# A change to a kernel

A Trainium2 kernel in raw Bass. Each change is traced through the code before it is run; then its result is given, and at the end why.

## The inputs

From the reference program:

~~~python
D_MODEL = 1024
BATCH = 1
SEQ = 512
DEPTH = 1
CHUNK = 64
MIX_WIDTH = D_MODEL
CONV_W = MIX_WIDTH // 2
LRU_W = MIX_WIDTH - CONV_W
N_CONV_HEADS = 8
N_LRU_HEADS = 8
CONV_HD = CONV_W // N_CONV_HEADS
LRU_HD = LRU_W // N_LRU_HEADS
SHORT_CONV_K = 3
LRU_CONV_K = 4
LRU_C = 8.0
N_IN = 3 * CONV_W + 2 * LRU_W
PEER_HEADS = 8
PEER_TOPK = 16
N_KEYS = 128
N_EXPERTS = N_KEYS * N_KEYS
PEER_DK = 128
PEER_DK_HALF = PEER_DK // 2
PEER_BLOCK = 128
EPS = 1e-6
Q_BLOCK = 128
A_HEADS = 8
A_HEAD_DIM = 64
A_WIDTH = A_HEADS * A_HEAD_DIM
B_HEADS = 8
B_Q_RANK = 256
B_KV_RANK = 128
B_NOPE = 64
B_ROPE = 32
B_V_DIM = 64
B_WIDTH = B_HEADS * B_V_DIM
ROPE_BASE = 10000.0
FFN_HIDDEN = 2816
NORM_EPS = 1e-6
NEG_INF = -1e30
IN_SIZES = (A_WIDTH, A_WIDTH, A_WIDTH, A_HEADS, B_Q_RANK, B_KV_RANK, B_ROPE, D_MODEL, D_MODEL)
IN_WIDTH = 3 * A_WIDTH + A_HEADS + B_Q_RANK + B_KV_RANK + B_ROPE + 2 * D_MODEL
_drawn_inputs = setup_inputs
def setup_inputs(seed=0):
    out = dict(first_inputs(seed))
    for name, value in second_inputs(seed + 1).items():
        if name != "x":
            out[name + "_2"] = value
    return out
def setup_inputs(seed=0):
    import zlib
    import numpy as np
    out = dict(_drawn_inputs(seed))
    spreads = {}
    factors = {'norm1_g': 4.772,
     'conv_b_b': 2.77,
     'b_r': 8.0,
     'b_i': 8.0,
     'gn_a': 8.0,
     'gn_b': 8.0,
     'norm2_g': 6.252,
     'norm_mix_g_2': 3.368,
     'q_a_norm_g_2': 8.0,
     'kv_a_norm_g_2': 8.0,
     'b_gate_2': 8.0,
     'norm_ffn_g_2': 6.956}
    for name, (base, spread) in spreads.items():
        noise = np.random.default_rng([zlib.crc32(name.encode()), seed]).standard_normal(out[name].shape)
        drawn = base * np.exp(spread * noise) if base else spread * noise
        out[name] = __import__('jax').numpy.asarray(drawn.astype(out[name].dtype))
    for name, factor in factors.items():
        out[name] = (out[name] * factor).astype(out[name].dtype)
    return out
~~~

## The kernel

This version passes the check below. Parts that the changes do not touch are left out, as marked.

~~~python
import math
from contextlib import ExitStack
import numpy as np
import concourse.bass as bass
from concourse import mybir
F32 = mybir.dt.float32
F32R = mybir.dt.float32r
I32 = mybir.dt.int32
U32 = mybir.dt.uint32
ALU = mybir.AluOpType
ACT = mybir.ActivationFunctionType
AX_X = mybir.AxisListType.X
P = 128
T = 512
D = 1024
KD = D // P
TB = T // P
EPS = 1e-6
NEG = -1e30
BLOCK = KD * P
HEADS = 8
# ... lines 22 to 24 left out
N_KEYS = 128
# ... lines 26 to 31 left out
TOK = 16
# ... lines 33 to 37 left out
FFN_TILES = 22
ATT_SCALE_A = HEAD_DIM ** -0.5
MASKED = 3 * ROPE + TB
# ... lines 41 to 43 left out
SPLIT = 3
# ... lines 45 to 47 left out
ROWS_AT = 256
TOGETHER = 2
HEAD_SUMS = 16
# ... lines 51 to 76 left out
class Signal:
    def __init__(self, sem, step, values, counting):
        self.sem, self.step, self.count, self.values, self.counting = sem, step, 0, values, counting
    def inc(self, key):
        self.count += self.step
        if self.counting:
            assert key not in self.values, key
            self.values[key] = self.count
        assert self.values[key] == self.count, key
        return self.sem, self.step
# ... lines 87 to 89 left out
        return key in self.values
    def also(self, key, of):
        self.values[key] = self.values[of]
    def now(self):
        return self.sem, self.count
class Banks:
    def __init__(self, tensors):
        self.tensors, self.order, self.at = tensors, [], {}
    def take(self, key):
        self.at[key] = len(self.order) % len(self.tensors)
        self.order.append(key)
        return self.tensors[self.at[key]]
# ... lines 102 to 104 left out
    def __getitem__(self, key):
        return self.tensors[self.at[key]]
def weight_plan():
    plan = [("w_in", i) for c in range(4) for i in (12 + c, 16 + c)]
    plan += [("w_in", i) for c in range(4) for i in (4 + c, 8 + c, c)]
    plan += [("w_out", i) for i in range(KD)] + [("w_q", i) for i in range(HEADS)]
# ... lines 111 to 122 left out
        plan += [("w_ffn_gate", f), ("w_ffn_up", f)]
    plan += [("w_ffn_down", m, c) for m in range(KD) for c in range(3)]
    return plan
MIX_ORDER = list(range(KEPT, N_GROUPS)) + list(range(KEPT))
PLAN = weight_plan()
BLOCK_AT = {name: n for n, name in enumerate(PLAN)}
# ... lines 129 to 134 stand in the diff
    name, i = PLAN[n][:2]
    if name == "w_ffn_down":
        c = PLAN[n][2] * BLOCK
        return a[name][i][:, c:c + block_width(n)]
    return a[name][i]
def build(nc, a, out_cols, values, counting):
    with ExitStack() as ctx:
# ... lines 142 to 151 left out
        hi_done = signal("weights_hi_done")
# ... lines 153 to 171 left out
        gate_stored = [signal(f"gate{i}_stored", 16) for i in range(4)]
# ... lines 173 to 180 left out
        banks = Banks([ctx.enter_context(nc.psum_tensor(f"bank{i}", [P, T], F32)) for i in range(N_BANKS)])
        stat_bank = ctx.enter_context(nc.psum_tensor("bank_stat", [P, T], F32))
# ... lines 183 to 196 left out
        ada = sb("ada", [P, 48])
        gain2 = sb("gain2", [P, KD])
        ada_sum = sb("ada_sum", [P, 48])
        h_hi = sb("h_hi", [P, KD, T], F32R)
        h_lo = sb("h_lo", [P, KD, T], F32R)
        square = sb("square", [P, 2, T])
        scaled = sb("scaled", [P, 2, T])
# ... lines 204 to 209 left out
        w_hi = [sb(f"weights_hi{i}", [P, BLOCK], F32R) for i in range(SPLIT)]
        w_lo = [sb(f"weights_lo{i}", [P, BLOCK], F32R) for i in range(SPLIT)]
# ... lines 212 to 236 left out
        y_hi = [h_hi[:, c, :] for c in range(4)] + [lru_hi[:, c, :] for c in range(4)]
        y_lo = [h_lo[:, c, :] for c in range(4)] + [lru_lo[:, c, :] for c in range(4)]
# ... lines 239 to 244 left out
        sums16 = sb("sums", [P, 4, TOPK, TOPK], F32, route)
# ... lines 246 to 356 left out
        def lo_done(n):
            return lo_pool[n] if n in POOL_LOW else lo_dve[n]
        def temporary(k):
            return ((scaled, square)[k // 2 % 2])[:, k % 2, :]
# ... lines 361 to 391 left out
        def hi_rows(h):
            return slice(64 * (h % 2), 64 * (h % 2) + 64)
# ... lines 394 to 396 left out
        block_over = {}
        ROUTED_AT = [[None] * HEADS + list(range(ROUTE_STEPS - HEADS))]
        for tb in range(1, TB):
# ... lines 400 to 403 left out
        for tb in range(SCATTERED, TB):
# ... lines 405 to 415 left out
        def tensor():
            M = nc.tensor
            def take(key):
                bank = banks.take(key)
                before = banks.before(key)
                for done in (act, dve):
                    if before in done:
                        M.wait_ge(*done[before])
                return bank
            def partial(key, bank, n, m_hi, m_lo, tiles, start, stop, ready=None):
                hi, lo = w_hi[n % SPLIT], w_lo[n % SPLIT]
                M.wait_ge(*hi_done[n])
                for i, (c, k) in enumerate(tiles):
# ... lines 429 to 433 left out
                M.wait_ge(*lo_done(n))
                for i, (c, k) in enumerate(tiles):
                    ins = M.matmul(bank[:], lo[:, c:c + P], m_hi[k], start=False, stop=stop and i == len(tiles) - 1)
                block_over[n] = key
                return ins
            def tiles_of(m, n=KD):
                return [m[:, k, :] for k in range(n)]
            def product(key, n, m_hi, m_lo, ready=None, order=range(KD), at=0):
                bank = take(key)
                tiles = [(at + k * P, k) for k in order]
                partial(key, bank, n, m_hi, m_lo, tiles, True, True, ready).then_inc(*pe.inc(key))
            def three(bank, w_h, w_l, m_h, m_l, start, stop):
# ... lines 446 to 462 stand in the diff
                ins.then_inc(*pe.inc(key))
            h_hi_tiles, h_lo_tiles = tiles_of(h_hi), tiles_of(h_lo)
            def h_ready(name):
                return lambda k: [act[name + "_hi", k], dve[name + "_lo", k]]
            def shift_row(half, js, at):
                for j in js:
                    b = ADA_ROWS[j]
                    M.wait_ge(*ada_landed[ada_slot(j)][j])
                    for n in range(2):
                        k = 2 * (b % 4) + n
                        ins = M.matmul(at[0:1, :], c_column[:, k:k + 1], ada_raw[ada_slot(j)][:, n * 512:n * 512 + 512],
                                       start=k == 0, stop=k == KD - 1)
                    ins.then_inc(*pe.inc(("ada", j)))
            def shift_columns(half):
                M.wait_ge(*act["ada_row", half])
                for q in range(4):
                    at = ROWS_AT + 4 * half + q
                    ins = M.matmul(stat_bank[:, at:at + 1], ada_row[0:1, half, q * P:(q + 1) * P], const("ones")[0:1, 0:1],
                                   start=True, stop=True)
                ins.then_inc(*pe.inc(("ada_columns", half)))
# ... lines 483 to 485 left out
            sums("x_sum", [x_parts[0]], 0)
            row = [take(("ada_row", half)) for half in range(2)]
# ... lines 488 to 490 left out
            spread("x_spread", 0)
            shift_row(0, rows[2:4], row[0])
            pe.also(("ada_row", 0), ("ada", rows[3]))
# ... lines 494 to 496 left out
            pe.also(("ada_row", 1), ("ada", rows[7]))
            shift_columns(1)
            ready = h_ready("h1")
            together = [take(("in", i)) for i in range(TOGETHER)]
            for k in range(KD):
                for done in ready(k):
                    M.wait_ge(*done)
                for i, bank in enumerate(together):
                    if k == 0:
                        M.wait_ge(*hi_done[i])
                    M.matmul(bank[:], w_hi[i][:, k * P:(k + 1) * P], h_lo[:, k, :], start=k == 0, stop=False)
                    M.matmul(bank[:], w_hi[i][:, k * P:(k + 1) * P], h_hi[:, k, :], start=False, stop=False)
            for i, bank in enumerate(together):
                M.wait_ge(*lo_done(i))
                for k in range(KD):
                    ins = M.matmul(bank[:], w_lo[i][:, k * P:(k + 1) * P], h_hi[:, k, :], start=False, stop=k == KD - 1)
                ins.then_inc(*pe.inc(("in", i)))
                block_over[i] = ("in", i)
            for i in range(TOGETHER, 8):
                product(("in", i), i, h_hi_tiles, h_lo_tiles)
            M.wait_ge(*gate_w_landed["gate_w"])
            for c in range(4):
                M.wait_ge(*dve["xc", c])
                for g in range(2):
                    bank = take(("gate", c, g))
                    M.matmul(bank[:], gate_w[:, g, c, :], xc[:, c, :], start=True, stop=True).then_inc(*pe.inc(("gate", c, g)))
            for i in range(8, 17):
                product(("in", i), i, h_hi_tiles, h_lo_tiles)
            def head_sums(tiles):
                for c in tiles:
                    M.wait_ge(*act["head_square", c])
                    sums(("head_sum", c), [square[:, c % 2, :]], HEAD_SUMS + 8 * c, groups=True)
            def head_spreads(tiles):
                for c in tiles:
                    M.wait_ge(*act["expanded", c])
                    spread(("head_spread", c), 0, expanded[c % 2])
            M.wait_ge(*act["x_root"])
            head_sums([4, 5, 6, 7])
            product(("in", 17), 17, h_hi_tiles, h_lo_tiles)
            head_spreads([4, 5, 6, 7])
            product(("in", 18), 18, h_hi_tiles, h_lo_tiles)
            M.wait_ge(*act["head_root", 4])
            head_sums([0, 1, 2])
            product(("in", 19), 19, h_hi_tiles, h_lo_tiles)
            def y_ready(c):
                return [act["y_hi", c], (pool if c % 2 else dve)["y_lo", c]]
            out_banks = [take(("out", k)) for k in range(2)]
            def out_tiles(tiles):
                for k, bank in enumerate(out_banks):
                    ins = partial(("out", k), bank, BLOCK_AT["w_out", k], y_hi, y_lo, [(c * P, c) for c in tiles],
                                  tiles[0] == 4, tiles[-1] == 3, y_ready if k == 0 else None)
                    if tiles[-1] == 3:
                        ins.then_inc(*pe.inc(("out", k)))
            head_spreads([0, 1, 2])
            out_tiles([4, 5, 6, 7])
            M.wait_ge(*act["head_root", 0])
            head_sums([3])
# ... lines 554 to 570 stand in the diff
                        M.wait_ge(*keys_landed["keys"])
                    for c in range(2):
                        bank = take(("score", h - 1, c))
                        for tb in range(TB):
                            ins = M.matmul(bank[:, tb * N_KEYS:(tb + 1) * N_KEYS],
                                           q_tile[64 * c:64 * c + 64, (h - 1) % 2, tb * P:(tb + 1) * P],
                                           keys[64 * c:64 * c + 64, h - 1, :], start=True, stop=True)
                        ins.then_inc(*pe.inc(("score", h - 1, c)))
            def hidden_product(j):
                product(("u", j), BLOCK_AT["expert_u", j], h_hi_tiles, h_lo_tiles)
            def turn_chosen(tb):
                bank = take(("turn", tb))
                M.wait_ge(*dve["routed", tb])
                for n in range(3):
                    ins = M.transpose(bank[:, n * P:(n + 1) * P], chosen[:, n, :], const("ident"))
                ins.then_inc(*pe.inc(("turn", tb)))
            def place(tb, quad):
                M.wait_ge(*dve["hot", tb, quad])
                hot, weights = one_hot[quad % N_HOT], hot_weight[quad % N_HOT]
                for half in range(2):
                    bank = take(("place", tb, quad, half))
                    for t in range(2):
                        ins = M.matmul(bank[:, 256 * t:256 * t + 256], hot[:, 2 * half + t, :],
                                       weights[:, 2 * half + t, :, :].rearrange("p h n -> p (h n)"), start=True, stop=True)
                    ins.then_inc(*pe.inc(("place", tb, quad, half)))
                pe.also(("place", tb, quad), ("place", tb, quad, 1))
# ... lines 597 to 602 left out
            for i, g in enumerate(MIX_ORDER):
# ... lines 604 to 607 left out
                for k in range(KD):
                    product(("v", g, k), BLOCK_AT["expert_v", g * KD + k], tiles_of(m_hi), tiles_of(m_lo),
                            (lambda n: [act["mix_hi", g, n], dve["mix_lo", g, n]]) if k == 0 else None)
            product("small", BLOCK_AT["w_small2", 0], h_hi_tiles, h_lo_tiles, h_ready("h3"))
            product(("latent", 0), BLOCK_AT["w_latent2", 0], h_hi_tiles, h_lo_tiles)
            for s, n in ((0, 0), (1, 1)):
# ... lines 614 to 618 left out
                sums(("x2_sum", s), [scaled[:, s, :], square[:, n, :]], 4 * s)
            product(("latent", 1), BLOCK_AT["w_latent2", 1], h_hi_tiles, h_lo_tiles)
            M.wait_ge(*dve["x2_both"])
            spread("h_scale", 8)
            product(("latent", 2), BLOCK_AT["w_latent2", 2], h_hi_tiles, h_lo_tiles)
# ... lines 624 to 626 left out
            sums("q_sum", [square[:, 0, :], square[:, 1, :]], 12)
            def latent_product(key, b, c, k, tile, start, stop):
                return three(banks[key][:], w_hi[b % SPLIT][:, c:c + P], w_lo[b % SPLIT][:, c:c + P],
                             latent_hi[tile], latent_lo[tile], start, stop)
            def queries(n):
                names = [("q_nope", p) for p in range(4)] if n == 0 else [("q_rope", 0), ("q_swap", 0), ("q_rope", 1), ("q_swap", 1)]
                b = BLOCK_AT["w_q_up", n]
                M.wait_ge(*hi_done[b])
                M.wait_ge(*lo_done(b))
                for key in names:
                    take(key)
                    at = key[1] if n == 0 else key[1] + (2 if key[0] == "q_swap" else 0)
                    for k in range(2):
                        ins = latent_product(key, b, k * 512 + at * P, k, k, k == 0, k == 1)
                    ins.then_inc(*pe.inc(key))
# ... lines 642 to 658 left out
            for n in range(4):
                b = BLOCK_AT["w_v2", n]
                M.wait_ge(*hi_done[b])
                M.wait_ge(*lo_done(b))
                for kk in range(2):
                    k = 2 * n + kk
                    for tb, bank in enumerate(taken):
                        w = slice(kk * 512, kk * 512 + 512)
                        t = slice(tb * P, tb * P + P)
                        ins = three(bank[:], h_hi[:, k, t], h_lo[:, k, t], w_hi[b % SPLIT][:, w], w_lo[b % SPLIT][:, w],
                                    k == 0, k == KD - 1)
                ins.then_inc(*pe.inc(("va_block", n)))
                block_over[b] = ("va_block", n)
            def keys_and_values(part):
                b = BLOCK_AT["w_kv_up", 0]
                M.wait_ge(*hi_done[b])
                M.wait_ge(*lo_done(b))
# ... lines 676 to 686 left out
            def gate_part(n, half):
                b = BLOCK_AT["w_gates2", n]
                hi, lo = w_hi[b % SPLIT], w_lo[b % SPLIT]
                if half == 0:
                    M.wait_ge(*hi_done[b])
# ... lines 692 to 698 left out
                if half == 1:
                    M.wait_ge(*lo_done(b))
                    for k in range(KD):
                        ins = M.matmul(stat_bank[:], lo[:, k * P:(k + 1) * P], h_hi[:, k, :], start=False, stop=k == KD - 1)
                    ins.then_inc(*pe.inc(("gates", n)))
                    block_over[b] = ("gates", n)
            def score(u):
# ... lines 706 to 724 left out
                for e, (bank, n, q) in enumerate(units):
                    M.matmul(bank[:, 0:n], query[:, h, q], key_hi[:, h, 0:n], start=False, stop=False)
                    if kind == 0:
                        M.matmul(bank[:, 0:n], pick_r[:, h:h + 1].broadcast_to([P, P]), bias_r[:, 0:n], start=False, stop=False)
                        ins = M.matmul(bank[:, n - P:n], ident_r[:], causal_r[:], start=False, stop=True)
                    else:
                        ins = M.matmul(bank[:, 0:n], q_rot(h)[0:MASKED, q], k_rot[0:MASKED, 0:n], start=False, stop=True)
                    ins.then_inc(*pe.inc(("att", u + e)))
            def turn(u):
# ... lines 734 to 736 left out
                for kb in range(i + 1):
                    ins = M.transpose(bank[:, kb * P:(kb + 1) * P], prob[u % 4][:, kb * P:(kb + 1) * P], const("ident"))
                ins.then_inc(*pe.inc(("att_turn", u)))
            def att_values(head_no):
# ... lines 741 to 747 left out
                for kb in range(TB):
                    blocks = slice(4 * kb, 3 * kb + TB)
# ... lines 750 to 752 left out
                    ins = M.matmul(bank[:, kb * P:T], lo, p_hi[:, blocks, :], start=False, stop=kb == TB - 1)
                ins.then_inc(*pe.inc(("att_values", head_no)))
# ... lines 755 to 763 left out
            for kind in range(2):
                for step in range(STEPS):
# ... lines 766 to 773 left out
                    if kind == 1 and step == STEPS - 3:
                        spread("final", 0)
# ... lines 776 to 792 left out
            for k in range(KD):
                product(("out2", k), BLOCK_AT["w_out2", k], tiles_of(merged_hi), tiles_of(merged_lo),
                        (lambda n: [act["merged_hi", n], dve["merged_lo", n]]) if k == 0 else None)
            for f in range(FFN_TILES):
                product(("ffn_gate", f), BLOCK_AT["w_ffn_gate", f], h_hi_tiles, h_lo_tiles, h_ready("h4") if f == 0 else None)
                if f == 0:
# ... lines 799 to 801 left out
                    sums("x3_sum", [scaled[:, 0, :], square[:, 1, :]], 0)
                product(("ffn_up", f), BLOCK_AT["w_ffn_up", f], h_hi_tiles, h_lo_tiles)
                if f == 0:
                    M.wait_ge(*dve["x3_rstd"])
                    spread("ffn_scale", 0)
            for m in range(KD):
                bank = take(("down", m))
                for c in range(3):
                    n = BLOCK_AT["w_ffn_down", m, c]
                    width = block_width(n) // P
                    ins = partial(("down", m, c), bank, n, tiles_of(f_hi, FFN_TILES), tiles_of(f_lo, FFN_TILES),
                                  [(t * P, 8 * c + t) for t in range(width)], c == 0, c == 2,
                                  (lambda f: [act["f_hi", f], dve["f_lo", f]]) if m == 0 else None)
                    ins.then_inc(*pe.inc(("down", m, c)))
# ... lines 816 to 818 left out
            sums("x4_sum", [scaled[:, 0, :], square[:, 1, :]], 0)
            M.wait_ge(*dve["x4_rstd"])
            spread("x4_spread", 0)
        def scalar():
            S = nc.scalar
            split = [0]
            def split_hi(limit):
                while split[0] < min(limit, len(PLAN)):
                    n = split[0]
                    w = block_width(n)
                    S.wait_ge(*raw_landed[n % RAW][n])
                    if n >= SPLIT:
                        S.wait_ge(*pe[block_over[n - SPLIT]])
                    S.activation(w_hi[n % SPLIT][:, 0:w], w_raw[n % RAW][:, 0:w], ACT.Copy).then_inc(*hi_done.inc(n))
# ... lines 833 to 838 stand in the diff
            def row_copy(half):
                S.wait_ge(*pe["ada_row", half])
                S.activation(ada_row[0:1, half, :], banks["ada_row", half][0:1, :], ACT.Copy).then_inc(*act.inc(("ada_row", half)))
            def h1_high(k):
                S.wait_ge(*dve["shift1", k // 4])
                S.wait_ge(*dve["h1_scaled", k])
                S.activation(h_hi[:, k, :], temporary(k), ACT.Identity, bias=ada[:, k:k + 1]).then_inc(*act.inc(("h1_hi", k)))
# ... lines 846 to 849 left out
            for k in range(KD):
                S.wait_ge(*x_landed[k][k])
                S.activation(x_parts[k], x[:, k, :], ACT.Square).then_inc(*act.inc(("x_square", k)))
            load_sqrt("x")
            S.wait_ge(*pe["x_sum"])
            root("x_root", 0, TB, D)
# ... lines 856 to 860 left out
            split_hi(1)
            h1_high(5)
            split_hi(TOGETHER)
# ... lines 864 to 868 left out
            for c in range(4):
                split_hi(2 * c + 3)
# ... lines 871 to 874 left out
                split_hi(2 * c + 4)
                S.wait_ge(*pe["in", 2 * c + 1])
                S.activation(y[:, 4 + c, :], banks["in", 2 * c + 1][:], ACT.Gelu_apprx_tanh).then_inc(*act.inc(("in", 2 * c + 1)))
            for c in range(4):
                for g, (dst, bias) in enumerate(((r_gate, "b_r"), (i_gate, "b_i"))):
                    S.wait_ge(*pe["gate", c, g])
                    S.activation(dst[:, c, :], banks["gate", c, g][:], ACT.Sigmoid, bias=col(bias, c)) \
                        .then_inc(*act.inc(("gate", c, g)))
            def gate_copy(c):
                n = 8 + 3 * c
                split_hi(n + 3)
# ... lines 886 to 890 left out
            split_hi(8 + 2 + 3)
# ... lines 892 to 898 left out
            split_hi(11 + 2 + 3)
# ... lines 900 to 903 left out
            split_hi(14 + 2 + 3)
            def head_squares(tiles):
                for c in tiles:
# ... lines 907 to 909 left out
                    if c in (0, 1):
                        S.wait_ge(*(pool if c else dve)["y_lo", 6 + c])
# ... lines 912 to 915 left out
                    S.activation(square[:, c % 2, :], y[:, c, :], ACT.Square).then_inc(*act.inc(("head_square", c)))
                at = HEAD_SUMS + 8 * tiles[0]
                S.wait_ge(*pe["head_sum", tiles[-1]])
                root(("head_root", tiles[0]), at, 8 * len(tiles), HEAD_DIM)
            def head_expand(tiles):
                for c in tiles:
                    at = HEAD_SUMS + 8 * c
                    if c == tiles[0]:
# ... lines 924 to 930 left out
                    S.activation(expanded[c % 2][:].rearrange("p (n d) -> p n d", d=HEAD_DIM),
                                 rms[:, at:at + 8].unsqueeze(2).broadcast_to([P, 8, HEAD_DIM]), ACT.Copy) \
                        .then_inc(*act.inc(("expanded", c)))
            def head_hi(tiles):
                for c in tiles:
# ... lines 936 to 938 left out
                    S.activation(y_hi[c], temporary(c), ACT.Identity, bias=0.0).then_inc(*act.inc(("y_hi", c)))
# ... lines 940 to 943 left out
            split_hi(18 + 3)
            head_squares([0, 1, 2])
            split_hi(19 + 3)
# ... lines 947 to 949 left out
            head_expand([3])
            head_hi([3])
            def x_squares(name, k):
                if k > 2:
                    S.wait_ge(*pool[name + "_added", k - 2])
                S.activation(scaled[:, 0, :] if k == 0 else square[:, k % 2, :], x[:, k, :], ACT.Square) \
# ... lines 956 to 962 stand in the diff
                    S.wait_ge(*dve["y_lo", 0])
                    S.wait_ge(*pool["y_lo", 1])
                if k == 1:
                    S.wait_ge(*pool["y_lo", 3])
# ... lines 967 to 984 stand in the diff
                if h:
                    for c in range(2):
                        S.wait_ge(*pe["score", h - 1, c])
                        S.activation(scores[:, :, h - 1, c, :], banks["score", h - 1, c][:].rearrange("p (t n) -> p t n", t=TB),
                                     ACT.Copy).then_inc(*act.inc(("score", h - 1, c)))
            def hidden_gelu(j):
                g, n = divmod(j, GROUP)
                split_hi(BLOCK_AT["expert_u", j] + 3)
# ... lines 993 to 1013 left out
            def placed(tb, quad):
                t0 = 4 * quad
                at, s = t0 % TOK, (tb * P + t0) // TOK
                if at == 0 and s >= SCATTERED * (P // TOK) + 2:
                    S.wait_ge(*stage_stored[s % 2][s - 2])
                if at == 0 and s == SCATTERED * (P // TOK) + 1:
# ... lines 1020 to 1046 left out
            for i, g in enumerate(MIX_ORDER):
# ... lines 1048 to 1077 left out
            S.activation(r_new, r_new, ACT.Sqrt, bias=col("eps"), scale=1.0 / D).then_inc(*act.inc("x2_new"))
# ... lines 1079 to 1082 left out
            for t in range(2):
                S.wait_ge(*dve["latent", t])
                S.activation(square[:, t, :], latent[:, t, :], ACT.Square).then_inc(*act.inc(("latent_square", t)))
            def hi_of_latent(n):
# ... lines 1087 to 1090 left out
                S.activation(latent_hi[n], temporary(n % 2), ACT.Identity, bias=0.0).then_inc(*act.inc(("latent_hi", n)))
# ... lines 1092 to 1094 left out
            for n in range(8):
                split_hi(BLOCK_AT["w_qk2", n] + 3)
                if n == 0:
# ... lines 1098 to 1100 left out
                    S.activation(square[:, 0, :], latent[:, 2, :], ACT.Square).then_inc(*act.inc(("latent_square", 2)))
# ... lines 1102 to 1145 left out
            def gate_2(n):
                S.wait_ge(*dve["gates", n])
                S.activation(gate_tile(n), gate_tile(n), ACT.Tanh, bias=gate_bias[:, n:n + 1], scale=0.5).then_inc(*act.inc(("gate_2", n)))
# ... lines 1149 to 1225 left out
            for k in range(KD):
                split_hi(BLOCK_AT["w_out2", k] + 3)
                S.wait_ge(*dve["x3", k])
                S.activation(h_hi[:, k, :], x[:, k, :], ACT.Copy, scale=col("norm_ffn", k)).then_inc(*act.inc(("h4_hi", k)))
# ... lines 1230 to 1252 left out
        def vector():
# ... lines 1254 to 1256 left out
            def split_lo(limit):
                while split[0] < min(limit, len(PLAN)):
                    n = split[0]
                    if n not in POOL_LOW:
                        w = block_width(n)
                        V.wait_ge(*hi_done[n])
                        V.tensor_tensor(w_lo[n % SPLIT][:, 0:w], w_raw[n % RAW][:, 0:w], w_hi[n % SPLIT][:, 0:w].bitcast(F32),
                                        ALU.subtract).then_inc(*lo_dve.inc(n))
                    split[0] += 1
            def chain(ins, key=None):
                steps[0] += 1
                ins.then_inc(*dve.inc(key or ("step", steps[0])))
# ... lines 1269 to 1279 left out
            def ada_tile(j):
                V.wait_ge(*ada_landed[ada_slot(j)][j])
                if ADA_BEFORE[j] is not None:
                    V.wait_ge(*dve["ada", ADA_BEFORE[j]])
                V.tensor_tensor_reduce(out=ada_scratch[:], in0=ada_raw[ada_slot(j)], in1=c_act[:], scale=1.0, scalar=0.0,
                                       op0=ALU.mult, op1=ALU.add, accum_out=ada_sum[:, ADA_ORDER[j]:ADA_ORDER[j] + 1]) \
                    .then_inc(*dve.inc(("ada", j)))
# ... lines 1287 to 1291 left out
            def rstd(root, key, at, n):
                V.wait_ge(*act[root])
                V.reciprocal(rms[:, at:at + n], rms[:, at:at + n]).then_inc(*dve.inc(key))
            def low(key, dst, tmp, hi, shift=None):
                if shift is None:
                    V.tensor_tensor(dst, tmp, hi.bitcast(F32), ALU.subtract).then_inc(*dve.inc(key))
                else:
                    V.scalar_tensor_tensor(dst, tmp, shift, hi.bitcast(F32), ALU.add, ALU.subtract).then_inc(*dve.inc(key))
# ... lines 1300 to 1319 left out
            for k in range(KD):
                V.wait_ge(*dve["ada", ADA_AT[8 + k]])
# ... lines 1322 to 1377 left out
            def lru_factor(c):
# ... lines 1379 to 1384 left out
                V.wait_ge(*act["gate", c, 1])
# ... lines 1386 to 1401 left out
            ada_tile(24)
            conv_gate(2)
            ada_tile(25)
            ada_tile(26)
            def head_rstd(tiles):
                rstd(("head_root", tiles[0]), ("head_rstd", tiles[0]), HEAD_SUMS + 8 * tiles[0], 8 * len(tiles))
            def head_lo(c):
                if c % 2 == 0:
                    V.wait_ge(*act["y_hi", c])
                    low(("y_lo", c), y_lo[c], temporary(c), y_hi[c])
            def head_norms(tiles):
                for c in tiles:
# ... lines 1414 to 1416 left out
                    if c == 0:
                        V.wait_ge(*dve["y_lo", 4])
                    if c == 1:
                        V.wait_ge(*pool["y_lo", 5])
                    if c in (2, 3):
                        V.wait_ge(*pe["head_sum", 2 if c == 2 else 3])
                    V.scalar_tensor_tensor(temporary(c), y[:, c, :], col("gn", c), banks["head_spread", c][:], ALU.mult, ALU.mult) \
                        .then_inc(*dve.inc(("head_spread", c)))
                    dve.also(("y_scaled", c), ("head_spread", c))
                    if c != tiles[0]:
                        head_lo(c - 1)
                head_lo(tiles[-1])
            head_rstd([4, 5, 6, 7])
            ada_tile(27)
            ada_tile(28)
            head_norms([4, 5, 6, 7])
            conv_mult(3)
            ada_tile(29)
            ada_tile(30)
            head_rstd([0, 1, 2])
            conv_gate(3)
            ada_tile(31)
            ada_tile(32)
# ... lines 1440 to 1443 left out
            V.wait_ge(*dve["late"])
            def add_to_x(k, product, key, gate=None, done=None):
                V.wait_ge(*pe[done or product])
                if gate is None:
                    V.tensor_tensor(x[:, k, :], banks[product][:], x[:, k, :], ALU.add).then_inc(*dve.inc(product))
                else:
# ... lines 1450 to 1479 stand in the diff
                    for n, step in enumerate(turn):
                        if before[n]:
                            V.wait_ge(*before[n])
                        steps[0] += 1
                        step().then_inc(*dve.inc(("step", steps[0])))
                        before[n] = dve.now()
                for done in before:
                    V.wait_ge(*done)
            def top16(src, value, at, removed):
                return [lambda: V.max(value[:, 0:8], src),
                        lambda: V.max_index(at[:, 0:8], value[:, 0:8], src),
                        lambda: V.match_replace(src, value[:, 0:8], src, removed),
                        lambda: V.max(value[:, 8:16], src),
                        lambda: V.max_index(at[:, 8:16], value[:, 8:16], src)]
# ... lines 1494 to 1497 left out
            def route_tokens(tb):
# ... lines 1499 to 1513 left out
                for c in range(2):
                    for q in range(2):
                        hs = slice(4 * q, 4 * q + 4)
# ... lines 1517 to 1532 left out
                if tb < SCATTERED:
# ... lines 1534 to 1541 left out
                    w_out = share[:, tb, :].rearrange("p (h s) -> p h s", h=HEADS)
                else:
                    w_out = w
# ... lines 1545 to 1565 left out
            def placed_quad(tb, quad):
                for half in range(2):
                    V.wait_ge(*act["placed", tb, quad, half])
                    at = placed_at(tb, quad, half)
                    V.tensor_tensor(at, placed_part(tb, quad, half, 1), at, ALU.add).then_inc(*dve.inc(("place", tb, quad, half)))
# ... lines 1571 to 1679 left out
            def latent_scaled(t, spread):
                if t == 2:
                    V.wait_ge(*dve["latent_lo", 0])
                V.scalar_tensor_tensor(temporary(t % 2), latent[:, t, :], col("q_norm", t) if t < 2 else col("kv_norm"),
                                       banks[spread][:], ALU.mult, ALU.mult).then_inc(*dve.inc(("latent_scaled", t)))
# ... lines 1685 to 1863 left out
            for k in range(KD):
# ... lines 1865 to 1868 left out
                V.scalar_tensor_tensor(h_lo[:, k, :], x[:, k, :], col("norm_ffn", k), h_hi[:, k, :].bitcast(F32),
                                       ALU.mult, ALU.subtract).then_inc(*dve.inc(("h4_lo", k)))
            for f in range(FFN_TILES):
                s = silu[:, f % 2, :]
                split_lo(BLOCK_AT["w_ffn_gate", f] + 2)
                if f == 0:
                    rstd("x3_root", "x3_rstd", 0, TB)
                    split_lo(BLOCK_AT["w_ffn_up", f] + 2)
# ... lines 1877 to 1881 left out
                split_lo(BLOCK_AT["w_ffn_up", f] + 2)
# ... lines 1883 to 1886 left out
                low(("f_lo", f), f_lo[:, f, :], s, f_hi[:, f, :])
            for m in range(KD):
                split_lo(BLOCK_AT["w_ffn_down", m, 2] + 2)
                add_to_x(m, ("down", m), ("x4", m), done=("down", m, 2))
            rstd("x4_root", "x4_rstd", 0, TB)
# ... lines 1892 to 1895 left out
        def gpsimd():
            G = nc.gpsimd
            split = [0]
            def split_lo(limit):
                while split[0] < min(limit, len(PLAN)):
                    n = split[0]
                    if n in POOL_LOW:
                        w = block_width(n)
                        G.wait_ge(*hi_done[n])
                        G.tensor_tensor(w_lo[n % SPLIT][:, 0:w], w_raw[n % RAW][:, 0:w], w_hi[n % SPLIT][:, 0:w].bitcast(F32),
                                        ALU.subtract).then_inc(*lo_pool.inc(n))
                    split[0] += 1
            def x_adds(name, k, ready):
                if k == 1:
                    G.wait_ge(*act[name + "_square", 0])
                if 1 < k < KD - 1:
                    G.wait_ge(*pool[name + "_added", k - 1])
                if 0 < k < KD - 1:
                    G.wait_ge(*ready)
                    G.tensor_tensor(scaled[:, 0, :], scaled[:, 0, :], square[:, k % 2, :], ALU.add) \
                        .then_inc(*pool.inc((name + "_added", k)))
            G.memset(zeros[:], 0.0).then_inc(*pool.inc("zeros"))
            split_lo(1)
            G.memset(padded[:, :, 0:3], 0.0).then_inc(*pool.inc("pad"))
            for i in range(8):
                split_lo(i + 2)
            G.memset(conv_pad[:, :, 0:2], 0.0).then_inc(*pool.inc("conv_pad"))
            for i in range(8, 18):
                split_lo(i + 2)
            def head_lo(c):
                G.wait_ge(*act["y_hi", c])
                G.tensor_tensor(y_lo[c], temporary(c), y_hi[c].bitcast(F32), ALU.subtract).then_inc(*pool.inc(("y_lo", c)))
            head_lo(5)
            head_lo(7)
            split_lo(18 + 2)
            split_lo(19 + 2)
            split_lo(BLOCK_AT["w_out", 0] + 2)
            head_lo(1)
# ... lines 1934 to 1940 stand in the diff
            for tb in range(SCATTERED):
                G.wait_ge(*zeros_stored[tb][N_GROUPS - 1])
                G.wait_ge(*dve["routed", tb])
                for h in range(HEADS):
                    if h:
                        G.wait_ge(*scattered[tb, h - 1, TOPK - 1])
# ... lines 1947 to 1970 left out
            for k in range(KD - 1):
                for s in range(2):
                    if k:
# ... lines 1974 to 1976 left out
                        G.tensor_tensor(scaled[:, s, :], scaled[:, s, :], square[:, s, :], ALU.add) \
                            .then_inc(*pool.inc(("x2_added", s, k)))
            split_lo(BLOCK_AT["w_small2", 0] + 2)
            split_lo(BLOCK_AT["w_gates2", 0])
            for u, (kind, h, i) in enumerate(UNITS):
# ... lines 1982 to 1984 left out
            for m2 in range(4):
                split_lo(BLOCK_AT["w_branch_a", m2] + 2)
            for m2 in range(4):
                split_lo(BLOCK_AT["w_branch_b", m2] + 2)
            for k in range(KD):
                x_adds("x3", k, act["x3_square", k])
# ... lines 1991 to 1995 left out
            for m in range(KD):
                x_adds("x4", m, act["x4_square", m])
        def sync():
            Y = nc.sync
            loaded = [0]
            def load_weights(limit):
                while loaded[0] < min(limit, len(PLAN)):
                    n = loaded[0]
                    if n >= RAW:
                        Y.wait_ge(*lo_done(n - RAW))
# ... lines 2006 to 2044 left out
                if i == 8:
                    Y.wait_ge(*pool["zeros"])
                store_zeros()
                for j in {17: (28,), 18: (29, 30), 19: (31, 32)}.get(i, ()):
                    load_ada(j)
            for k in range(KD):
                load_weights(BLOCK_AT["w_out", k] + 5)
# ... lines 2052 to 2059 stand in the diff
                load_weights(BLOCK_AT["w_q", h] + 5)
                store_zeros()
                if 1 <= h < 6:
                    load_ada(42 + h)
            def save_hidden(j):
                g, n = divmod(j - HALF, GROUP)
                if j % HALF == 0 and 0 <= g < KEPT:
# ... lines 2067 to 2111 left out
            for n in range(4):
                r = slice(32 * n, 32 * n + 32)
                for i, part in enumerate((rot_hi, rot_lo, rot_hi)):
# ... lines 2115 to 2126 left out
            for i, tiles in enumerate((q_rot_a, q_rot_b)):
                Y.dma_start(tiles[0:MASKED, :, :].bitcast(F32), rot_store[:, 4 * i:4 * i + 4, :]).then_inc(*q_rot_landed[i].inc(i))
# ... lines 2129 to 2197 left out
    out["w_out"] = in_tiles(i["w_out"][0])
    out["w_q"] = in_tiles(i["w_q"][0])
# ... lines 2200 to 2248 left out
~~~

## The check

Each version is built for the chip and then run in the instruction-level simulator with its race detector on. The run must end, and the outputs must be finite and agree with the reference within bounds. A version can fail by a data race, a semaphore race, a deadlock, NaN or inf, wrong values, a read of memory that it has not written, or a refusal by the build. The simulator fills memory that was never written with NaN and refuses most reads of bytes that still belong to an earlier tile.

## Change 1, to the kernel above

~~~diff
--- before.py
+++ after.py
@@ -129,6 +129,8 @@
 POOL_LOW = set(range(0, BLOCK_AT["expert_u", 2])) \
     | set(range(BLOCK_AT["expert_v", (MIX_ORDER[-1] + 1) * KD - 1] + 2, BLOCK_AT["w_gates2", 0])) \
     | set(range(BLOCK_AT["w_branch_a", 1], BLOCK_AT["w_branch_b", 3] + 2))
+POOL_LOW -= {BLOCK_AT["w_q", 1], BLOCK_AT["w_q", 2]}
+HALVES = (slice(0, T // 2), slice(T // 2, T))
 def block_width(n):
     return min(BLOCK, FFN_TILES * P - PLAN[n][2] * BLOCK) if PLAN[n][0] == "w_ffn_down" else BLOCK
 def block_source(a, n):
@@ -446,17 +448,17 @@
                 M.matmul(bank, w_h, m_l, start=start, stop=False)
                 M.matmul(bank, w_h, m_h, start=False, stop=False)
                 return M.matmul(bank, w_l, m_h, start=False, stop=stop)
-            def sums(key, tiles, at, groups=False):
+            def sums(key, tiles, at, groups=False, blocks=range(TB)):
                 n = 2 if groups else 1
                 picked = const("head_pick") if groups else const("ones")[:, 0:1]
-                for tb in range(TB):
+                for tb in blocks:
                     for i, tile in enumerate(tiles):
                         ins = M.matmul(stat_bank[:, at + n * tb:at + n * tb + n], tile[:, tb * P:tb * P + P], picked,
                                        start=i == 0, stop=i == len(tiles) - 1)
                 ins.then_inc(*pe.inc(key))
-            def spread(key, at, expanded_values=None):
+            def spread(key, at, expanded_values=None, blocks=range(TB)):
                 bank = take(key)
-                for tb in range(TB):
+                for tb in blocks:
                     r = rms[:, at + tb:at + tb + 1].broadcast_to([P, P]) if expanded_values is None \
                         else expanded_values[:, tb * P:tb * P + P]
                     ins = M.matmul(bank[:, tb * P:tb * P + P], r, const("ident"), start=True, stop=True)
@@ -554,17 +556,59 @@
             out_tiles([0, 1, 2])
             head_spreads([3])
             out_tiles([3])
-            for k in range(2, KD):
+            for k in range(2, KD - 1):
                 product(("out", k), BLOCK_AT["w_out", k], y_hi, y_lo, None, order=[4, 5, 6, 7, 0, 1, 2, 3])
+            def third(bank, w, k, m, t, start=False, stop=False):
+                return M.matmul(bank[:, HALVES[t]], w[:, k * P:(k + 1) * P], m[:, HALVES[t]], start=start, stop=stop)
+            def last_out_high(t):
+                for i, k in enumerate([4, 5, 6, 7, 0, 1, 2, 3]):
+                    third(last_bank, w_hi[last_out % SPLIT], k, y_lo[k], t, start=i == 0)
+                    third(last_bank, w_hi[last_out % SPLIT], k, y_hi[k], t)
+            def last_out_low(t):
+                for k in [4, 5, 6, 7, 0, 1, 2, 3]:
+                    ins = third(last_bank, w_lo[last_out % SPLIT], k, y_hi[k], t, stop=k == 3)
+                ins.then_inc(*pe.inc(("out", KD - 1, t)))
+            def half_sums(name, t):
+                M.wait_ge(*act[name + "_square", KD - 1, t])
+                sums((name + "_sum", t), [scaled[:, 0, :], square[:, 1, :]], 0, blocks=(2 * t, 2 * t + 1))
+            last_out = BLOCK_AT["w_out", KD - 1]
+            last_bank = take(("out", KD - 1))
+            M.wait_ge(*hi_done[last_out])
+            M.wait_ge(*lo_done(last_out))
+            last_out_high(0)
+            last_out_low(0)
+            last_out_high(1)
             M.wait_ge(*act["head_root", 3])
             M.wait_ge(*pool["x1_added", 6])
-            M.wait_ge(*act["x1_square", 7])
-            sums("x1_sum", [scaled[:, 0, :], square[:, 1, :]], 0)
-            M.wait_ge(*dve["x1_rstd"])
-            spread("x1_spread", 0)
+            half_sums("x1", 0)
+            last_out_low(1)
+            block_over[last_out] = ("out", KD - 1, 1)
+            M.wait_ge(*dve["x1_rstd", 0])
+            spread(("x1_spread", 0), 0, blocks=(0, 1))
+            M.wait_ge(*act["x1_root", 0])
+            half_sums("x1", 1)
+            first_q = [BLOCK_AT["w_q", h] for h in range(2)]
+            q_banks = [take(("q", h)) for h in range(2)]
+            for t in range(2):
+                for k in range(KD):
+                    M.wait_ge(*act["h2_hi", t, k])
+                    M.wait_ge(*dve["h2_lo", t, k])
+                    for h, n in enumerate(first_q):
+                        if t == 0 and k == 0:
+                            M.wait_ge(*hi_done[n])
+                            M.wait_ge(*lo_done(n))
+                        third(q_banks[h], w_hi[n % SPLIT], k, h_lo_tiles[k], t, start=k == 0)
+                        third(q_banks[h], w_hi[n % SPLIT], k, h_hi_tiles[k], t)
+                        ins = third(q_banks[h], w_lo[n % SPLIT], k, h_hi_tiles[k], t, stop=k == KD - 1)
+                        if t == 1 and k == KD - 1:
+                            ins.then_inc(*pe.inc(("q", h)))
+                            block_over[n] = ("q", h)
+                    if t == 0 and k == 1:
+                        M.wait_ge(*dve["x1_rstd", 1])
+                        spread(("x1_spread", 1), 0, blocks=(2, 3))
             for h in range(HEADS + 1):
-                if h < HEADS:
-                    product(("q", h), BLOCK_AT["w_q", h], h_hi_tiles, h_lo_tiles, h_ready("h2") if h == 0 else None)
+                if 2 <= h < HEADS:
+                    product(("q", h), BLOCK_AT["w_q", h], h_hi_tiles, h_lo_tiles)
                 if h:
                     M.wait_ge(*act["q", h - 1])
                     if h == 1:
@@ -833,6 +877,13 @@
                     split[0] += 1
             def load_sqrt(name):
                 S.activation(rms[0:1, 95:96], col("eps")[0:1], ACT.Sqrt).then_inc(*act.inc(name + "_table"))
+            def square_half(name, t):
+                S.wait_ge(*dve[name, KD - 1, t])
+                S.activation(square[:, 1, HALVES[t]], x[:, KD - 1, HALVES[t]], ACT.Square) \
+                    .then_inc(*act.inc((name + "_square", KD - 1, t)))
+            def root_half(name, t):
+                S.wait_ge(*pe[name + "_sum", t])
+                root((name + "_root", t), 2 * t, 2, D)
             def root(key, at, n, width):
                 S.activation(rms[:, at:at + n], stat_bank[:, at:at + n], ACT.Sqrt, bias=col("eps"),
                              scale=1.0 / width).then_inc(*act.inc(key))
@@ -956,7 +1007,7 @@
                     .then_inc(*act.inc((name + "_square", k)))
                 if k == KD - 2:
                     load_sqrt(name)
-            for k in range(KD):
+            for k in range(KD - 1):
                 split_hi(BLOCK_AT["w_out", k] + 3)
                 S.wait_ge(*dve["x1", k])
                 if k == 0:
@@ -967,18 +1018,28 @@
                 if k == 2:
                     S.wait_ge(*dve["y_lo", 2])
                 x_squares("x1", k)
-            S.wait_ge(*pe["x1_sum"])
-            root("x1_root", 0, TB, D)
+            split_hi(BLOCK_AT["w_out", KD - 1] + 3)
+            S.wait_ge(*pool["x1_added", KD - 3])
+            def h2_high(t, k):
+                S.wait_ge(*dve["h2_scaled", t, k])
+                S.activation(h_hi[:, k, HALVES[t]], temporary(k)[:, HALVES[t]], ACT.Identity, bias=ada[:, 24 + k:25 + k]) \
+                    .then_inc(*act.inc(("h2_hi", t, k)))
+            square_half("x1", 0)
+            root_half("x1", 0)
+            square_half("x1", 1)
+            h2_high(0, 0)
+            root_half("x1", 1)
+            for k in range(1, KD):
+                h2_high(0, k)
+            split_hi(BLOCK_AT["w_q", 0] + 3)
             for k in range(KD):
-                S.wait_ge(*dve["h2_scaled", k])
-                S.activation(h_hi[:, k, :], temporary(k), ACT.Identity, bias=ada[:, 24 + k:25 + k]) \
-                    .then_inc(*act.inc(("h2_hi", k)))
+                h2_high(1, k)
             for h in range(HEADS + 1):
                 if h < HEADS:
                     split_hi(BLOCK_AT["w_q", h] + 3)
                     S.wait_ge(*pe["q", h])
                     if h < 2:
-                        S.wait_ge(*dve["h2_lo", 4 + h])
+                        S.wait_ge(*dve["h2_lo", 1, 4 + h])
                     if h >= 2:
                         S.wait_ge(*pe["score", h - 2, 1])
                     S.activation(q_tile[:, h % 2, :], banks["q", h][:], ACT.Copy).then_inc(*act.inc(("q", h)))
@@ -1450,30 +1511,45 @@
                     V.scalar_tensor_tensor(x[:, k, :], banks[product][:], gate, x[:, k, :], ALU.mult, ALU.add) \
                         .then_inc(*dve.inc(product))
                 dve.also(key, product)
-            for k in range(KD):
+            def add_half(name, product, t, gate=1.0):
+                V.wait_ge(*pe[product, KD - 1, t])
+                V.scalar_tensor_tensor(x[:, KD - 1, HALVES[t]], banks[product, KD - 1][:, HALVES[t]], gate, x[:, KD - 1, HALVES[t]],
+                                       ALU.mult, ALU.add).then_inc(*dve.inc((name, KD - 1, t)))
+            for k in range(KD - 1):
                 add_to_x(k, ("out", k), ("x1", k), ada[:, 16 + k:17 + k])
-                for j in (33 + k,) if k < 7 else ():
-                    ada_tile(j)
+                ada_tile(33 + k)
                 if k == KD - 2:
                     ada_columns(24, 32, 0.0, "shift2")
                     ada_columns(32, 40, 1.0, "scale2")
                     V.wait_ge(*dve["scale2"])
                     V.tensor_tensor(gain2[:], ada[:, 32:40], cols("norm2", 8), ALU.mult).then_inc(*dve.inc("gain2"))
-            rstd("x1_root", "x1_rstd", 0, TB)
+            add_half("x1", "out", 0, ada[:, 23:24])
+            split_lo(BLOCK_AT["w_q", 1] + 1)
+            rstd(("x1_root", 0), ("x1_rstd", 0), 0, 2)
+            add_half("x1", "out", 1, ada[:, 23:24])
+            dve.also(("out", KD - 1), ("x1", KD - 1, 1))
             V.wait_ge(*dve["gain2"])
-            V.wait_ge(*pe["x1_spread"])
-            def h2_lo(k):
-                V.wait_ge(*act["h2_hi", k])
-                low(("h2_lo", k), h_lo[:, k, :], temporary(k), h_hi[:, k, :], ada[:, 24 + k:25 + k])
-            for k in range(KD):
+            def h2_scaled(t, k):
+                if k == 0:
+                    V.wait_ge(*pe["x1_spread", t])
                 if k >= 4:
-                    V.wait_ge(*dve["h2_lo", k - 4])
-                V.scalar_tensor_tensor(temporary(k), x[:, k, :], gain2[:, k:k + 1], banks["x1_spread"][:], ALU.mult, ALU.mult) \
-                    .then_inc(*dve.inc(("h2_scaled", k)))
-                if k:
-                    h2_lo(k - 1)
-            dve.also("x1_spread", ("h2_scaled", KD - 1))
-            h2_lo(KD - 1)
+                    V.wait_ge(*dve["h2_lo", t, k - 4])
+                V.scalar_tensor_tensor(temporary(k)[:, HALVES[t]], x[:, k, HALVES[t]], gain2[:, k:k + 1],
+                                       banks["x1_spread", t][:, HALVES[t]], ALU.mult, ALU.mult).then_inc(*dve.inc(("h2_scaled", t, k)))
+                if k == KD - 1:
+                    dve.also(("x1_spread", t), ("h2_scaled", t, k))
+            def h2_lo(t, k):
+                V.wait_ge(*act["h2_hi", t, k])
+                low(("h2_lo", t, k), h_lo[:, k, HALVES[t]], temporary(k)[:, HALVES[t]], h_hi[:, k, HALVES[t]], ada[:, 24 + k:25 + k])
+            for t in range(2):
+                for k in range(KD):
+                    h2_scaled(t, k)
+                    if k:
+                        h2_lo(t, k - 1)
+                    if t == 0 and k == 1:
+                        rstd(("x1_root", 1), ("x1_rstd", 1), 2, 2)
+                h2_lo(t, KD - 1)
+            split_lo(BLOCK_AT["w_q", 2] + 1)
             def lockstep(*chains):
                 before = [None] * len(chains)
                 for turn in zip(*chains):
@@ -1934,7 +2010,8 @@
             head_lo(3)
             for k in range(KD):
                 split_lo(BLOCK_AT["w_out", k] + 2)
-                x_adds("x1", k, act["x1_square", k])
+                if k < KD - 1:
+                    x_adds("x1", k, act["x1_square", k])
             for h in range(HEADS):
                 split_lo(BLOCK_AT["w_q", h] + 2)
             split_lo(BLOCK_AT["expert_u", 2])
@@ -2052,8 +2129,8 @@
                 store_zeros()
                 for j in (range(33, 37) if k == 0 else (36 + k,) if k < 7 else ()):
                     load_ada(j)
-            Y.wait_ge(*pe["out", KD - 1])
-            Y.wait_ge(*act["x1_square", KD - 1])
+            Y.wait_ge(*pe["out", KD - 1, 1])
+            Y.wait_ge(*act["x1_square", KD - 1, 1])
             Y.wait_ge(*dve["gain2"])
             Y.dma_start(keys, a["keys"]).then_inc(*keys_landed.inc("keys"))
             for h in range(HEADS):
~~~

### Trace

1. Diff, in order.
- `POOL_LOW` loses `w_q` blocks 1 and 2, which moves two low halves to the vector engine. `HALVES` names columns 0:256 and 256:512.
- `sums` and `spread` gain `blocks`. They touch `stat_bank` and spread banks.
- Tensor: the last `w_out` tile is built in two column halves of one bank, with increments `("out", 7, 0)` and `("out", 7, 1)`. Sums and spreads are halved, and `q` 0 and 1 are accumulated together by halves.
- Scalar: adds `square_half`, `root_half` and `h2_high(t, k)`, and splits weights at new places.
- Vector: adds `add_half`, halved `h2_scaled`/`h2_lo`, and two `split_lo` calls.
- Pool: `x_adds` drops k=7. Sync: its waits are renamed.

2. Block numbers. `w_in` has 8+12=20 blocks, so `w_out` is 20..27 and `w_q` is 28..35. Blocks 29 and 30 leave `POOL_LOW`. Pool's `split_lo` skips them, and vector `split_lo(BLOCK_AT["w_q", 1] + 1)` covers up to 29, the second call up to 30. Each low half is written exactly once, under `lo_dve`, and `lo_done(n)` picks `lo_dve`. Complete.

3. Can the weight waits circle? Scalar `split_hi(30)` precedes `square_half`. Block 29 needs `pe[block_over[26]]`, which is `("out", 6)`, issued earlier on the tensor queue. Vector waits for `hi_done[29]` after `add_half(0)`, so that is met. `split_hi(31)` does block 30 and needs `("out", 7, 1)`, raised by `last_out_low(1)` before the spread. Vector's wait on `hi_done[30]` comes after both halves of h2. Block 31 needs `("q", 0)`, raised at t=1, k=7. No cycle here. The raw-slot loader is partly left out.

4. The reduction chain: `add_half(0)` → `square_half(0)` → `half_sums 0` → `root_half(0)` → `rstd 0` → `spread 0`. Tensor waits between: `pool["x1_added", 6]` needs only squares to 6. Second half: `last_out_low(1)` precedes the wait on `x1_rstd 0`, so `add_half(1)`, `square_half(1)` and `half_sums 1` follow. Vector runs `h2_scaled(0,0)`, `h2_scaled(0,1)`, `h2_lo(0,0)`, then `rstd 1`. Scalar runs `h2_high(0,0)` then `root_half(1)`. Tensor reaches `spread 1` after k=1, whose `h2_lo(0,1)` lies after `rstd 1` on vector. All are reachable, so no deadlock.

5. Do the temporaries collide? `temporary(0)` is `scaled[:, 0]`, which `half_sums 1` may read in columns 256:512 while `h2_scaled(0,0)` writes 0:256. These are disjoint. `temporary(3)` is `square[:, 1]`; its half 0 was read by `half_sums 0`, which precedes `spread 0`. For t=1, `V.wait_ge(*pe["x1_spread", t])` follows `half_sums 1`. The reuse at k≥4 waits `h2_lo(t, k-4)`, itself after `h2_hi`. `square_half` overwrites slot 1 after pool's `x1_added` 5, held by `S.wait_ge(*pool["x1_added", KD - 3])`.

6. `y_hi`/`y_lo` 0..3 are `h_hi`/`h_lo` tiles. Does `h2_high(0,0)` write under the last product? Scalar has first run `square_half("x1", 1)`, which waits `dve["x1", 7, 1]`, which waits `("out", 7, 1)`. The product is done by then.

7. Written bits. In `q_banks`, t=1, k=0 uses `start=True` on columns 256:512 and clears the whole bank's bits, but half 0 has ended at k=7 and its data stay. The same holds for `last_bank`: half 1 starts after `last_out_low(0)`. Values are right.

8. `stat_bank`: `root_half(0)` reads columns 0:2, and `half_sums 1` writes 2:4 of the same bank. `M.wait_ge(*act["x1_root", 0])` stands between them. The columns differ, so the wait keeps the two engines off one bank. The older code likewise holds `head_sums([0, 1, 2])` (columns 16 on) behind `act["head_root", 4]`, whose read covers columns 48 on.

9. Is `last_bank` treated so? Tensor order: `last_out_high(0)`, `last_out_low(0)`, which raises `("out", 7, 0)`, then at once `last_out_high(1)`: 16 matmuls into `bank[:, 256:512]`, and later 8 more in `last_out_low(1)`. Vector `add_half("x1", "out", 0, ...)` does `V.wait_ge(*pe[product, KD - 1, t])` with t=0, then reads `banks["out", 7][:, 0:256]`. The only wait released is that of half 0. Tensor has no wait on vector before `last_out_high(1)`.
 Bank tensors are [128, 512] fp32, 2 KiB per partition, so both halves are one bank on all four quadrants. The Trainium skill's PSUM page states that a TensorE write and a VectorE read of one bank and quadrant collide even at disjoint columns, with an error and wrong data. `last_out_low(1)` is in fact held indirectly: `half_sums 0` waits `act["x1_square", 7, 0]`, which needs `add_half(0)`. The 16 matmuls of `last_out_high(1)` are not held by anything.

10. Other shared banks. The `x1_spread` halves use separate banks, through separate `take` keys. `q` banks are read by scalar only after `("q", h)`, when both halves are complete. `spread 1` inside the q loop writes another bank. `("out", 7)` release is recorded by `dve.also(("out", KD - 1), ("x1", KD - 1, 1))`, after both reads.

11. Weighing. Buffers, values and queue order close. The unclosed place is the read of `last_bank` half 0 beside 16 unordered writes to half 1. Bytes do not overlap, so a byte-level check would let it through; a check by bank would report it. The two bank-wide waits of step 8 suggest that banks are checked, and the check counts a PSUM bank conflict as a data race. The forecast is a data race on that bank, with passing left possible if columns alone are compared.

Verdict before the run: it fails with a data race (chance of passing: 30 in 100).

### Result

The version failed with a data race.

~~~text
PsumBankConflict: PSUM bank conflict (core 0): DVE READ(bank4) and the earlier PE WRITE(bank4) both use PSUM bank 4, partitions 0-31, and nothing orders them: the earlier instruction is PE instruction #792 and engine DVE is only synchronized with PE instructions through #776.
Prior Instruction I-1014 :  PE Matmult out=[dt.float32@bank4_set+256:[[512, 128], [1, 256]]] in=[dt.float32r@h_hi_set+1792:[[4096, 128], [1, 256]], dt.float32r@weights_hi0_set+384:[[1024, 128], [1, 128]]] start_tensor_calc=False stop_tensor_calc=False tile_size=(128, 128) tile_position=(0, 0) 
Current Instruction I-16966 : DVE TensorScalarPtr wait:S[tensor_done]>=64 out=[dt.float32@residual_set+3584:[[4096, 128], [1, 256]]] in=[dt.float32@bank4_set:[[512, 128], [1, 256]], dt.float32@ada_set+23:[[48, 128], [1, 1]], dt.float32@residual_set+3584:[[4096, 128], [1, 256]]] op0=AluOpType.mult reverse0=False op1=AluOpType.add reverse1=False apply_transpose=False is_tensor_scalar_addr=False is_scalar_tensor_tensor=True is_tensor_tensor_scan=False negate_second_output=False  update:S[vector_done]++1
~~~

## Trying a fix

Step 9 found it: `bank4` is `last_bank`, I-1014 (PE #792) is in `last_out_high(1)`, and I-16966 is `add_half("x1", "out", 0, ...)`, synchronized only through #776. A repair can order that read before half 1; a wait leaves the bank rotation unchanged.

~~~diff
--- before.py
+++ after.py
@@ -578,4 +578,5 @@
             last_out_high(0)
             last_out_low(0)
+            M.wait_ge(*dve["x1", KD - 1, 0])
             last_out_high(1)
             M.wait_ge(*act["head_root", 3])
~~~

The increment `("x1", 7, 0)` comes from the vector instruction that reads half 0, so every write of half 1 follows that read. That instruction needs only `("out", 7, 0)`, already raised, and `half_sums("x1", 0)` depends on it later anyway, so no new circle appears. The old bank assignment stays. The remaining risk is a fault that the first error hid, perhaps in left-out storage overlaps or loader waits; passing is likely. Chance of passing: 86 in 100.

The patched version passed the check.

The run confirms that the added wait closes the named conflict, with no further fault under this check; the patched version was not run on a chip. It cures the fault, but gives up the overlap of `last_out_high(1)` with `add_half(0)`; a second bank would keep it. The forecast's "needs only `("out", 7, 0)`" gives only that instruction's own wait and is too narrow for ruling out a circle: in the vector queue `add_half(0)` also follows earlier work, such as `V.wait_ge(*dve["scale2"])`.

## Why change 1 failed

The bytes are disjoint, but the deciding rule, in the Trainium skill's PSUM page and in the message, goes by bank and 32-partition quadrant. Before the change, one `product` with one increment finished the whole bank before `add_to_x` read it.

A run on a chip would go wrong if the accesses meet: the page measured status 1004 and mostly wrong data for colliding reads, disjoint columns included.

The trace in hindsight. Step 9 decided it, and its count of 16 matmuls and its remark on `last_out_low(1)` both hold; the added wait brings forward an order that step 9 had found for `last_out_low(1)` alone. Step 11 inferred from the waits in step 8 that banks are checked, which was a guess; the message settles it. Step 3 left the raw-slot loader open because its lines are partly left out; the patched version's pass settles that for the simulator. No second fault was named.

To carry over. When a change splits one PSUM product into column halves that are released separately, check whether TensorE still writes the second half while another engine reads or writes the first: disjoint columns of one bank and quadrant still conflict, so order the accesses or use separate banks.
